# A change to a kernel

A Trainium2 kernel in Tile. Each change is traced through the code before it is run; then its result is given, and at the end why.

## The inputs

From the reference program:

~~~python
D_MODEL = 1024
BATCH = 1
SEQ = 512
DEPTH = 2
CHUNK = 64
Q_BLOCK = 128
HEAD_DIM = 128
N_MIX_HEADS = D_MODEL // HEAD_DIM
MIX_WIDTH = N_MIX_HEADS * HEAD_DIM
A_HEADS = N_MIX_HEADS // 2
B_HEADS = N_MIX_HEADS - A_HEADS
C_HEADS = N_MIX_HEADS // 2
D_HEADS = N_MIX_HEADS - C_HEADS
A_HALF = HEAD_DIM // 2
A_W = A_HEADS * HEAD_DIM
B_W = B_HEADS * HEAD_DIM
C_W = C_HEADS * HEAD_DIM
D_W = D_HEADS * HEAD_DIM
CONV_W = 4
ROPE_THETA = 10000.0
RMS_EPS = 1e-6
PLE_DIM = 256
N_GROUPS = 4
EXPERTS_PER_GROUP = 4
N_EXPERTS = N_GROUPS * EXPERTS_PER_GROUP
TOP_K_IN_GROUP = 2
EXPERT_FF = D_MODEL // 2
EVEN_SPLITS = (A_W, A_W, A_W, B_W, B_W, B_W, B_W, B_HEADS, B_HEADS)
ODD_SPLITS = (C_W, C_W, C_W, C_W, C_HEADS, C_HEADS, D_W, D_W, D_W, D_HEADS)
EVEN_IN = sum(EVEN_SPLITS)
ODD_IN = sum(ODD_SPLITS)
kernel_name = 'hybrid_chunk_causal_trunk'
_first_inputs = setup_inputs
_narrow_inputs = setup_inputs
~~~

The reference program's inputs, by name, type and shape:

~~~text
x: float32 [1, 512, 1024]
p: float32 [2, 1, 512, 256]
norm_mix: float32 [2, 1024]
norm_ffn: float32 [2, 1024]
norm_final: float32 [1024]
ab_w_in: float32 [1, 1024, 3592]
ab_w_out: float32 [1, 1024, 1024]
a_lam_q1: float32 [1, 64]
a_lam_k1: float32 [1, 64]
a_lam_q2: float32 [1, 64]
a_lam_k2: float32 [1, 64]
a_subln: float32 [1, 128]
b_conv: float32 [1, 4, 1024]
b_igate_bias: float32 [1, 4]
b_fgate_bias: float32 [1, 4]
b_norm: float32 [1, 128]
cd_w_in: float32 [1, 1024, 3596]
cd_w_out: float32 [1, 1024, 1024]
c_conv: float32 [1, 4, 1536]
c_a_log: float32 [1, 4]
c_dt_bias: float32 [1, 4]
c_norm: float32 [1, 128]
d_fgate_bias: float32 [1, 4]
moe_w_group: float32 [2, 1024, 4]
moe_b_group: float32 [2, 4]
moe_w_router: float32 [2, 1024, 16]
moe_b_router: float32 [2, 16]
moe_w_gate: float32 [2, 16, 1024, 512]
moe_w_up: float32 [2, 16, 1024, 512]
moe_w_down: float32 [2, 16, 512, 1024]
ple_w_gate: float32 [2, 1024, 1024]
ple_w_proj: float32 [2, 256, 1024]
~~~

## The kernel

This version passes the check below. Parts that the changes do not touch are left out, as marked.

~~~python
import math
from contextlib import ExitStack
import concourse.bass as bass
import concourse.tile as tile
from concourse import mybir
from concourse._compat import with_exitstack
F32 = mybir.dt.float32
F32R = mybir.dt.float32r
BF = mybir.dt.bfloat16
I32 = mybir.dt.int32
AF = mybir.ActivationFunctionType
OP = mybir.AluOpType
AX = mybir.AxisListType
S = 512
DM = 1024
T = 4
KD = 8
NH = 4
HD = 128
NE = 16
FF = 512
EPS = 1e-6
NEG = -1e30
NX = 7
C_ID, C_IOTA, C_I16, C_E128, C_ONE, C_PIDX, C_GLOB = 0, 128, 256, 272, 288, 289, 296
C_MT, C_CH, C_LT, C_SEL, C_LOAD = 296, 424, 552, 680, 896
C_MN, C_COS, C_SIN, C_EVEN = 1192, 1704, 2216, 1536
C_BAND, C_MP, C_MS, C_ODD, C_END = 2728, 3624, 3752, 1152, 3880
P_SUB, P_BN, P_CN, P_CB, P_CC, P_GE, P_GO, P_RB, P_END = 0, 1, 2, 3, 35, 83, 86, 89, 91
RINGS = (0, 1, 2, 1, 0, 2, 1, 0, 2, 1)
RAW, SPLIT, LOW, MORE = 3, 4, 4, 3
AHEAD = (2, 2)
RB = {"v": 4, "w": 8, "c0": 10, "c1": 10}
PB = {"m": 4, "w": 4}
ODD_ORDER = ["C0", "C1", "V", "D0", "C2", "C3", ("C0", "C1"), "D1", ("D0", "C2"), "D2", "D3", ("C3", "D1", "D2", "D3")]
EVEN_OUT = [(0, 1, 2, 3), (4, 5, 6, 7)]
def _head(name):
    return int(name[1]) + (NH if name[0] == "D" else 0)
def _outs(heads):
    return [("out", nh, heads[i], heads[i + 1]) for nh in range(2) for i in range(0, len(heads), 2)]
def _layer_units(layer):
    if layer == 0:
        u = [("T", 2, k) for k in range(4)] + [("gates", 0)]
        for n in range(NH):
            u += [("F", 0, n), ("F", 1, n)]
        u += [("T", 5, k) for k in range(4)] + [("T", 6, k) for k in range(4)]
        for n in range(NH):
            u += [("F", 3, n), ("F", 4, n)]
        for heads in EVEN_OUT:
            u += _outs(heads)
    else:
        u = [("gates", 1)]
        for o in ODD_ORDER:
            if o == "V":
                u += [("T", 8, k) for k in range(4)]
            elif isinstance(o, tuple):
                u += _outs([_head(n) for n in o])
            else:
                u += [("F", i, int(o[1])) for i in ((0, 1, 2, 3) if o[0] == "C" else (6, 7))]
    if len(u) % 2:
        u += [("pad",)]
    u += [("router", layer), ("p", layer), ("pp", 0), ("pp", 1)]
    for e in range(NE + 1):
        u += [(m, e, k) if e < NE else ("pad",) for m in ("gate", "up") for k in range(4)]
        u += [("down", e - 1, k) if e else ("pad",) for k in range(4)]
    for nh in range(2):
        u += [("pg", nh, k) for k in range(4)]
    return u
UNITS = _layer_units(0) + _layer_units(1)
FIRST = [UNITS.index(("router", l)) // 2 + 2 for l in range(2)]
@with_exitstack
def tile_hybrid_trunk(ctx, tc, x, wst, gains, small, lam, cst, out, stop=None):
    nc = tc.nc
    def pool_(name, bufs, **k):
        return tc.tile_pool(name=name, bufs=bufs, reuse_waits="tile", **k)
    const = ctx.enter_context(pool_("const", 1))
    st = ctx.enter_context(pool_("st", 2))
    dram = ctx.enter_context(tc.tile_pool(name="dram", bufs=1, space=bass.MemoryType.DRAM))
    mm = nc.tensor.matmul
    act = nc.scalar.activation
    stt = nc.vector.scalar_tensor_tensor
    ts = nc.vector.tensor_scalar
    tt = nc.vector.tensor_tensor
    nc.scalar.preload_act_table_set("natural_log_exp_and_others")
    h = const.tile([128, T, DM], F32, name="h")
    sm = const.tile([128, P_END], F32, name="sm")
    cs = const.tile([128, C_GLOB], F32, name="cs")
    ident = cs[:, C_ID:C_ID + 128]
    iota = cs[:, C_IOTA:C_IOTA + 128]
    epsc = const.tile([128, 1], F32, name="epsc")
    nc.vector.memset(epsc, EPS)
    onesm = const.tile([128, 128], F32, name="onesm")
    nc.vector.memset(onesm, 1.0)
    onesb = const.tile([128, 128], BF, name="onesb")
    nc.vector.memset(onesb, 1.0)
    identb = const.tile([128, 128], BF, name="identb")
    maskc = const.tile([128, 128], BF, name="maskc")
    maskq = const.tile([128, 128], BF, name="maskq")
    ltri = const.tile([128, 128], BF, name="ltri")
    sel = const.tile([36, NH, 128], F32R, name="sel")
    class W:
        psum = None
        banks = {}
        ring = ""
        xtp = None
        pos = 0
        next = 0
        loaded = {}
        more = None
        rings = None
        turn = 0
    rawp = ctx.enter_context(pool_("rawp", RAW))
    wp = ctx.enter_context(pool_("wp", SPLIT))
    gp = ctx.enter_context(pool_("gp", 1))
    xt = [None, None]
    def room(cx):
        W.xtp = cx.enter_context(pool_("xt", 1))
    def transposed():
        xt[:] = [W.xtp.tile([128, KD, S], F32R, name="xt" + i) for i in "hl"]
    def banks(cx, **n):
        W.psum = cx.enter_context(pool_("psum", 1, space=bass.MemoryType.PSUM))
        W.banks = n
        W.ring = "w"
    def pm(shape):
        return W.psum.tile(shape, F32, name="m", bufs=W.banks["m"])
    def pw(shape):
        n = W.ring if W.ring in W.banks else "w"
        return W.psum.tile(shape, F32, name=n, bufs=W.banks[n])
    def gain_bc(i):
        g = gp.tile([128, DM], F32, name="gbc")
        nc.sync.dma_start(out=g, in_=gains[i:i + 1, :].to_broadcast([128, DM]))
        return g
    def load(src, eng=None, pool=None):
        ring = pool or rawp
        if W.rings and not pool:
            ring = W.rings[W.turn % len(W.rings)]
            W.turn += 1
        r = ring.tile([128, 2, 1024], F32, name="raw")
        (eng or nc.sync).dma_start(out=r, in_=src)
        return r
    def split(src, a=None):
        hi = wp.tile([128, 1024], F32R, name="whi")
        nc.scalar.copy(hi, src)
        lo = wp.tile([128, 1024], F32R, name="wlo")
        nc.vector.tensor_sub(lo, src, hi.bitcast(F32))
        if a:
            return (hi.rearrange("p (a b) -> p a b", a=a), lo.rearrange("p (a b) -> p a b", a=a))
        return hi, lo
    def ahead(eng=None, pool=None):
        c = W.next
        W.loaded[c] = load(wst[c], eng, pool)
        W.next += 1
    def load_x(t):
        nc.sync.dma_start(out=h[:, t, :], in_=x[t * 128:(t + 1) * 128, :])
    load_x(0)
    nc.sync.dma_start(out=cs, in_=cst[:, :C_GLOB])
    gain = gain_bc(0)
    ahead()
    for t in range(1, T):
        load_x(t)
    nc.sync.dma_start(out=sm, in_=small)
    nc.vector.tensor_copy(identb, ident)
    def unit(kind, a=None):
        while UNITS[W.pos][0] == "pad":
            W.pos += 1
        assert UNITS[W.pos][0] == kind, (UNITS[W.pos], kind)
        c, half = divmod(W.pos, 2)
        if c not in W.loaded:
            W.next = c
            ahead()
        W.pos += 1
        return split(W.loaded[c][:, half, :], a)
    def mm3(ps, l, r, start, stop):
        mm(ps, l[0], r[0], start=start, stop=False)
        mm(ps, l[0], r[1], start=False, stop=False)
        mm(ps, l[1], r[0], start=False, stop=stop)
    def norm_tile(pool, t, gbc, xn=None):
        ss = st.tile([128, 2], F32, name="nss", bufs=4)
        if xn is None:
            xn = pool.tile([128, DM], F32, name="xn")
        act(xn, h[:, t, :], AF.Square, accum_out=ss[:, 0:1])
        act(ss[:, 1:2], ss[:, 0:1], AF.Ln, bias=epsc, scale=1.0 / DM)
        act(ss[:, 0:1], ss[:, 1:2], AF.Exp, scale=-0.5)
        stt(xn, h[:, t, :], ss[:, 0:1], gbc, op0=OP.mult, op1=OP.mult)
        return xn
    def to_T(src, t):
        for half in range(2):
            ps = pw([128, 4, 128])
            for d in range(4):
                k = 4 * half + d
                nc.tensor.transpose(ps[:, d, :], src[:, k * 128:(k + 1) * 128], ident)
            o = (slice(None), slice(4 * half, 4 * half + 4), slice(t * 128, (t + 1) * 128))
            nc.scalar.copy(xt[0][o], ps)
            nc.vector.tensor_sub(xt[1][o], ps, xt[0][o].bitcast(F32))
    def proj_f(w, parts=1):
        ps = pm([128, S])
        for i in range(parts):
            c = slice(i * S // parts, (i + 1) * S // parts)
            for k in range(KD):
                mm3(ps[:, c], (w[0][:, k, :], w[1][:, k, :]), (xt[0][:, k, c], xt[1][:, k, c]), k == 0, k == KD - 1)
        return ps
    def proj_t(emit):
        ps = [pm([128, 512]) for _ in range(T)]
        for i in range(4):
            w = unit("T", 2)
            for t in range(T):
                c = slice(t * 128, (t + 1) * 128)
                for j in range(2):
                    k = 2 * i + j
                    mm3(ps[t], (xt[0][:, k, c], xt[1][:, k, c]), (w[0][:, j, :], w[1][:, j, :]), k == 0, k == 7)
        for t in range(T):
            emit(t, ps[t])
    def values(v):
        def emit(t, ps):
            for n in range(NH):
                nc.scalar.copy(v[n][:, t, :HD], ps[:, n * 128:(n + 1) * 128])
        proj_t(emit)
    def conv_silu(tmp, ps, wcol, o, scale=1.0):
        acc = tmp()
        act(acc, ps, AF.Copy, scale=sm[:, wcol + 3:wcol + 4])
        for j in range(1, 4):
            stt(acc[:, j:], ps[:, :S - j], sm[:, wcol + 3 - j:wcol + 4 - j], acc[:, j:], op0=OP.mult, op1=OP.add)
        e = tmp()
        nc.gpsimd.tensor_scalar(e, acc, -80.0, None, op0=OP.max)
        act(e, e, AF.Exp, scale=-1.0)
        act(e, e, AF.Ln, bias=1.0)
        act(e, e, AF.Exp, scale=-1.0)
        stt(o, acc, scale, e, op0=OP.mult, op1=OP.mult)
    def rows_split(r, rows):
        nc.vector.memset(r.bitcast(F32), 0.0)
        nc.scalar.copy(r[0:4, :], rows)
        nc.vector.tensor_sub(r[32:36, :], rows, r[0:4, :].bitcast(F32))
    def bcast(rows, n, which=None):
        ps = pw([128, S])
        mm(ps, (sel if which is None else which)[:, n, :], rows, start=True, stop=True)
        return ps
    def log_sigmoid_rows(r4, ps, r0, bias):
        f, a = r4(), r4()
        ts(f, ps[r0:r0 + 4, :], bias, None, op0=OP.add)
        ts(a, f, -1.0, None, op0=OP.mult)
        tt(a, a, f, op=OP.max)
        act(a, a, AF.Exp, scale=-1.0)
        act(a, a, AF.Ln, bias=1.0)
        stt(f, f, 0.0, a, op0=OP.min, op1=OP.subtract)
        return f, a
    def cols_of(c, rows):
        ps = pw([128, T, NH])
        for t in range(T):
            nc.tensor.transpose(ps[:, t, :], rows[:, t * 128:(t + 1) * 128], ident[:4, :4])
        nc.vector.tensor_copy(c, ps)
    def mean_ln(tmp, src, scale):
        sq = tmp()
        act(sq, src, AF.Square)
        ps = pw([128, S])
        mm(ps, onesm, sq, start=True, stop=True)
        l = tmp()
        act(l, ps, AF.Ln, bias=epsc, scale=scale)
        return l
    def out_proj(mix):
        m = len(mix)
        for nh in range(2):
            w = [unit("out", 2) for _ in range(m // 2)]
            for t in range(T):
                c = slice(t * 128, (t + 1) * 128)
                ps = pm([128, 512])
                for j in range(m):
                    x_, w_ = mix[j], w[j // 2]
                    mm3(ps, (x_[0][:, c], x_[1][:, c]), (w_[0][:, j % 2, :], w_[1][:, j % 2, :]), j == 0, j == m - 1)
                r = slice(nh * 512, (nh + 1) * 512)
                tt(h[:, t, r], h[:, t, r], ps, op=OP.add)
    def softmax_block(p, ps, n):
        nm = st.tile([128, 4], F32, name="nm", bufs=6)
        nc.vector.reduce_max(nm[:, 0:1], ps[:, :n], axis=AX.X)
        ts(nm[:, 1:2], nm[:, 0:1], -1.0, None, op0=OP.mult)
        act(p[:, :n], ps[:, :n], AF.Exp, bias=nm[:, 1:2], accum_out=nm[:, 2:3])
        nc.vector.reciprocal(nm[:, 3:4], nm[:, 2:3])
        return p, nm[:, 3:4]
    def put_T(wt, p, i):
        ps = pw([128, 4, 128])
        for j in range(i + 1):
            nc.tensor.transpose(ps[:, j, :], p[:, j * 128:(j + 1) * 128], ident)
        nc.scalar.copy(wt[:, :i + 1, i * 128:(i + 1) * 128], ps[:, :i + 1, :])
    def put_Tj(wt, p, i):
        ps = pw([128, 4, 128])
        for j in range(i + 1):
            nc.tensor.transpose(ps[:, j, :], p[:, j * 128:(j + 1) * 128], ident)
        for j in range(i + 1):
            nc.scalar.copy(wt[j][:, i * 128:(i + 1) * 128], ps[:, j, :])
    def pv(v, wt):
        o = pw([128, S])
        for j in range(T):
            w = wt[j] if isinstance(wt, list) else wt[:, j]
            mm(o[:, j * 128:], v[:, j, :HD], w[:, j * 128:], start=(j == 0), stop=(j == T - 1))
        return o
    yrow = dram.tile([NE * 128 + 1, DM], F32, name="yrow")
    xrow = dram.tile([S, DM], F32, name="xrow")
    def norm_T(g, more=None):
        with pool_("np", 4) as np_:
            xns = [norm_tile(np_, t, g) for t in range(T)]
            transposed()
            for t, xn in enumerate(xns):
                to_T(xn, t)
            if more:
                more(np_)
    def masks(pool):
        c2 = pool.tile([128, C_LOAD], F32, name="c2", bufs=1)
        nc.gpsimd.dma_start(out=c2, in_=cst[:, C_MT:C_MT + C_LOAD])
        nc.vector.tensor_copy(maskq, c2[:, 0:128])
        nc.vector.tensor_copy(maskc, c2[:, 128:256])
        nc.vector.tensor_copy(ltri, c2[:, 256:384])
        nc.vector.tensor_copy(sel, c2[:36, 384:896].rearrange("p (h c) -> p h c", h=NH))
    def finish(pool, src, bufs=7):
        hi = pool.tile([128, S], F32R, name="mixh", bufs=bufs)
        lo = pool.tile([128, S], F32R, name="mixl", bufs=bufs)
        nc.scalar.copy(hi, src)
        nc.vector.tensor_sub(lo, src, hi.bitcast(F32))
        return hi, lo
    def even_mixer():
        with ExitStack() as cx:
            room(cx)
            banks(cx, m=5, w=3)
            norm_T(gain, masks)
            mp = cx.enter_context(pool_("mp", 2))
            xp = cx.enter_context(pool_("xp", 2))
            tmp = lambda: mp.tile([128, S], F32, name="tmp", bufs=8)
            ce = mp.tile([128, C_EVEN], F32, name="ce", bufs=1)
            nc.gpsimd.dma_start(out=ce, in_=cst[:, C_MN:C_MN + C_EVEN])
            mn, cosb, sinb = ce[:, 0:S], ce[:, S:2 * S], ce[:, 2 * S:3 * S]
            cosb = cosb[:, None, :].to_broadcast([128, 2, S])
            sinb = sinb[:, None, :].to_broadcast([128, 2, S])
            acol = mp.tile([128, T, NH], F32, name="acol", bufs=1)
            ecol = mp.tile([128, T, NH], F32, name="ecol", bufs=1)
            mrs = mp.tile([36, S], F32R, name="mrs", bufs=1)
            lmb = st.tile([128, 4], F32, name="lmb", bufs=1)
            sgain = st.tile([128, 1], F32, name="sgain", bufs=1)
            nlam = lmb[:, 2:3]
            lm = mp.tile([128, 4, 64], F32, name="lm", bufs=1)
            nc.gpsimd.dma_start(out=lm, in_=lam[None].to_broadcast([128, 4, 64]))
            lmt = mp.tile([128, 2, 64], F32, name="lmt", bufs=1)
            tt(lmt, lm[:, 0:4:2, :], lm[:, 1:4:2, :], op=OP.mult)
            nc.vector.reduce_sum(lmb[:, 0:2], lmt, axis=AX.X)
            act(lmb[:, 0:2], lmb[:, 0:2], AF.Exp)
            lam_init = 0.8 - 0.6 * math.exp(-0.3 * 0)
            stt(lmb[:, 2:3], lmb[:, 0:1], -1.0, lmb[:, 1:2], op0=OP.mult, op1=OP.add)
            ts(lmb[:, 2:3], lmb[:, 2:3], -lam_init, None, op0=OP.add)
            ts(sgain, sm[:, P_SUB:P_SUB + 1], 1.0 - lam_init, None, op0=OP.mult)
            va = [mp.tile([128, T, HD + 1], F32, name="v", bufs=6) for _ in range(NH)]
            values(va)
            gps = proj_f(unit("gates", 8))
            r4 = lambda: tmp()[0:4, :]
            lf, ar = log_sigmoid_rows(r4, gps, 32, sm[32:36, P_GE:P_GE + 1])
            fc = r4()
            one4 = cs[0:4, C_ONE:C_ONE + 1].to_broadcast([4, S])
            nc.vector.tensor_tensor_scan(fc, one4, lf, 0.0, op0=OP.mult, op1=OP.add)
            stt(ar, gps[0:4, :], sm[0:4, P_GE:P_GE + 1], fc, op0=OP.add, op1=OP.subtract)
            mr = r4()
            nc.vector.tensor_tensor_scan(mr, one4, ar, 0.0, op0=OP.mult, op1=OP.max)
            cols_of(acol, ar)
            em = lf
            tt(em, fc, mr, op=OP.add)
            ts(em, em, -85.0, None, op0=OP.max)
            act(em, em, AF.Exp, scale=-1.0)
            rows_split(mrs, mr)
            cols_of(ecol, em)
            mix = []
            for n in range(NH):
                qk = mp.tile([128, 2, S], F32, name="qk")
                for i in range(2):
                    ps = proj_f(unit("F", 8))
                    act(qk[:, i, :], ps, AF.Copy, scale=0.125 if i == 0 else 1.0)
                sw = mp.tile([128, 2, S], F32, name="sw", bufs=1)
                for q in range(4):
                    nc.gpsimd.dma_start(out=sw[q * 32:(q + 1) * 32], in_=qk[(q ^ 1) * 32:(q ^ 1) * 32 + 32])
                nc.gpsimd.tensor_tensor(sw, sw, sinb, op=OP.mult)
                tt(qk, qk, cosb, op=OP.mult)
                tt(qk, qk, sw, op=OP.add)
                wt = mp.tile([128, 4, S], F32, name="wt", bufs=1)
                for i in range(T):
                    nk = 128 * (i + 1)
                    pr = []
                    for m in range(2):
                        ps = pw([128, S])
                        r = slice(64 * m, 64 * m + 64)
                        mm(ps[:, :nk], qk[r, 0, i * 128:(i + 1) * 128], qk[r, 1, :nk], start=True, stop=False)
                        mm(ps[:, nk - 128:nk], identb, maskc, start=False, stop=True)
                        pr.append(softmax_block(tmp(), ps, nk))
                    c1 = st.tile([128, 1], F32, name="c1", bufs=4)
                    tt(c1, pr[1][1], nlam, op=OP.mult)
                    ts(pr[1][0][:, :nk], pr[1][0][:, :nk], c1, None, op0=OP.mult)
                    stt(pr[0][0][:, :nk], pr[0][0][:, :nk], pr[0][1], pr[1][0][:, :nk], op0=OP.mult, op1=OP.add)
                    put_T(wt, pr[0][0], i)
                o = pv(va[n], wt)
                l = mean_ln(tmp, o, 1.0 / HD)
                act(l, l, AF.Exp, scale=-0.5)
                stt(l, o, sgain, l, op0=OP.mult, op1=OP.mult)
                mix.append(finish(xp, l))
            vb = [mp.tile([128, T, HD + 1], F32, name="v", bufs=6) for _ in range(NH)]
            for n in range(NH):
                nc.gpsimd.memset(vb[n][:, :, HD:], 1.0)
            values(vb)
            og = mp.tile([128, T, 512], F32, name="og", bufs=1)
            proj_t(lambda t, ps: ts(og[:, t, :], ps, -80.0, None, op0=OP.max))
            act(og, og, AF.Exp, scale=-1.0)
            act(og, og, AF.Ln, bias=1.0)
            act(og, og, AF.Exp, scale=-1.0)
            mixb = []
            for n in range(NH):
                qk = mp.tile([128, 2, S], F32, name="qk")
                q, k = qk[:, 0, :], qk[:, 1, :]
                conv_silu(tmp, proj_f(unit("F", 8)), P_CB + 4 * n, q)
                conv_silu(tmp, proj_f(unit("F", 8)), P_CB + 4 * (NH + n), k, HD ** -0.5)
                if n == NH - 1:
                    out_proj(mix)
                mb = bcast(mrs, n)
                at = mp.tile([128, 4, S], F32, name="wt", bufs=1)
                for j in range(T):
                    c = slice(j * 128, S)
                    stt(at[:, j, c], mb[:, c], acol[:, j, n:n + 1], mn[:, :S - j * 128], op0=OP.subtract, op1=OP.max)
                    act(at[:, j, c], at[:, j, c], AF.Exp, scale=-1.0)
                    ps = pw([128, S])
                    mm(ps[:, c], k[:, j * 128:(j + 1) * 128], q[:, c], start=True, stop=True)
                    tt(at[:, j, c], at[:, j, c], ps[:, c], op=OP.mult)
                nd = [pw([128, 2, HD + 1]) for _ in range(2)]
                for t in range(T):
                    for j in range(t + 1):
                        mm(nd[t // 2][:, t % 2, :], at[:, j, t * 128:(t + 1) * 128], vb[n][:, j, :],
                           start=(j == 0), stop=(j == t))
                dn = st.tile([128, 2, T], F32, name="dn")
                for i in range(2):
                    act(dn[:, 0, 2 * i:2 * i + 2], nd[i][:, :, HD], AF.Abs)
                tt(dn[:, 0, :], dn[:, 0, :], ecol[:, :, n], op=OP.max)
                nc.vector.reciprocal(dn[:, 0, :], dn[:, 0, :])
                o = tmp()
                o3 = o.rearrange("p (t d) -> p t d", t=T)
                sq = tmp()
                for t in range(T):
                    c = slice(t * 128, (t + 1) * 128)
                    ts(o[:, c], nd[t // 2][:, t % 2, :HD], dn[:, 0, t:t + 1], None, op0=OP.mult)
                    act(sq[:, c], o[:, c], AF.Square, accum_out=dn[:, 1, t:t + 1])
                act(dn[:, 1, :], dn[:, 1, :], AF.Ln, bias=epsc, scale=1.0 / HD)
                act(dn[:, 1, :], dn[:, 1, :], AF.Exp, scale=-0.5)
                for t in range(T):
                    stt(o3[:, t, :], o3[:, t, :], dn[:, 1, t:t + 1], og[:, t, n * 128:(n + 1) * 128],
                        op0=OP.mult, op1=OP.mult)
                ps = pw([128, T, 128])
                for t in range(T):
                    nc.tensor.transpose(ps[:, t, :], o3[:, t, :], ident)
                ps = ps.rearrange("p t d -> p (t d)")
                hi = xp.tile([128, S], F32R, name="mixh", bufs=7)
                lo = xp.tile([128, S], F32R, name="mixl", bufs=7)
                bn = sm[:, P_BN:P_BN + 1]
                act(hi, ps, AF.Copy, scale=bn)
                stt(lo, ps, bn, hi.bitcast(F32), op0=OP.mult, op1=OP.subtract)
                mixb.append((hi, lo))
            out_proj(mixb)
    def odd_mixer():
        with ExitStack() as cx:
            room(cx)
            banks(cx, **PB)
            norm_T(gain_bc(2))
            mp = cx.enter_context(pool_("mp", 2))
            xp = cx.enter_context(pool_("xp", 2))
            tmp = lambda: mp.tile([128, S], F32, name=W.ring, bufs=RB[W.ring])
            co = mp.tile([128, C_ODD], F32, name="co", bufs=1)
            nc.gpsimd.dma_start(out=co, in_=cst[:, C_BAND:C_BAND + C_ODD])
            band = lambda i: co[:, 128 * i:128 * i + 128][:, None, :].to_broadcast([128, T, 128])
            mpos = co[:, C_MP - C_BAND:C_MP - C_BAND + 128]
            mstr = co[:, C_MS - C_BAND:C_MS - C_BAND + 128]
            idb = ident[:, None, :].to_broadcast([128, T, 128])
            q3 = lambda a: a.rearrange("p (c i) -> p c i", c=T)
            blk = lambda a, c: a[:, c * 128:(c + 1) * 128]
            bcol = mp.tile([128, T, NH], F32, name="bcol", bufs=1)
            betc = mp.tile([128, T, NH], F32, name="betc", bufs=1)
            ktc = mp.tile([128, T, NH], F32, name="ktc", bufs=1)
            brs = mp.tile([36, S], F32R, name="brs", bufs=1)
            crs = mp.tile([36, S], F32R, name="crs", bufs=1)
            gps = proj_f(unit("gates", 8), 2)
            r4 = lambda: tmp()[0:4, :]
            one4 = cs[0:4, C_ONE:C_ONE + 1].to_broadcast([4, S])
            ea = st.tile([4, 1], F32, name="ea", bufs=1)
            act(ea, sm[0:4, P_GO + 1:P_GO + 2], AF.Exp)
            sp, sa = r4(), r4()
            ts(sp, gps[0:4, :], sm[0:4, P_GO:P_GO + 1], None, op0=OP.add)
            ts(sa, sp, -1.0, None, op0=OP.mult)
            tt(sa, sa, sp, op=OP.max)
            act(sa, sa, AF.Exp, scale=-1.0)
            act(sa, sa, AF.Ln, bias=1.0)
            stt(sp, sp, 0.0, sa, op0=OP.max, op1=OP.add)
            ts(sp, sp, ea, -1.0, op0=OP.mult, op1=OP.mult)
            for c in range(T):
                nc.vector.tensor_tensor_scan(blk(sa, c), blk(one4, c), blk(sp, c), 0.0, op0=OP.mult, op1=OP.add)
            cols_of(bcol, sa)
            rows_split(brs, sa)
            be = r4()
            ts(be, gps[32:36, :], -80.0, None, op0=OP.max)
            act(be, be, AF.Exp, scale=-1.0)
            act(be, be, AF.Ln, bias=1.0)
            act(be, be, AF.Exp, scale=-1.0)
            cols_of(betc, be)
            act(ktc, bcol, AF.Exp)
            tt(ktc, ktc, betc, op=OP.mult)
            lf, fc = log_sigmoid_rows(r4, gps, 64, sm[64:68, P_GO:P_GO + 1])
            nc.vector.tensor_tensor_scan(fc, one4, lf, 0.0, op0=OP.mult, op1=OP.subtract)
            rows_split(crs, fc)
            mix = {}
            def mixer_c(o_, n):
                q, k, v = tmp(), tmp(), tmp()
                pt = 1 if n else 2
                conv_silu(tmp, proj_f(unit("F", 8), pt), P_CC + 4 * n, q)
                conv_silu(tmp, proj_f(unit("F", 8), pt), P_CC + 4 * (NH + n), k)
                conv_silu(tmp, proj_f(unit("F", 8), pt), P_CC + 4 * (2 * NH + n), v)
                gc = tmp()
                nc.scalar.copy(gc, proj_f(unit("F", 8)))
                for src, sc in ((q, HD ** -0.5), (k, 1.0)):
                    l = mean_ln(tmp, src, 1.0)
                    act(l, l, AF.Exp, scale=-0.5)
                    stt(src, src, sc, l, op0=OP.mult, op1=OP.mult)
                bb = bcast(brs, n)
                dc = st.tile([128, 2, T], F32, name="dc")
                nc.vector.tensor_copy(dc[:, 0, :], bb[:, 127::128])
                tt(dc[:, 1, :], dc[:, 0, :], bcol[:, :, n], op=OP.subtract)
                act(dc, dc, AF.Exp)
                gn, gt, qd = tmp(), tmp(), tmp()
                for c in range(T):
                    stt(blk(gn, c), blk(bb, c), bcol[:, c, n:n + 1], mstr, op0=OP.subtract, op1=OP.max)
                    stt(blk(gt, c), blk(bb, c), bcol[:, c, n:n + 1], mpos, op0=OP.subtract, op1=OP.min)
                act(qd, bb, AF.Exp)
                act(gn, gn, AF.Exp, scale=-1.0)
                act(gt, gt, AF.Exp)
                tt(qd, qd, q, op=OP.mult)
                col = lambda a: a[:, :, None].to_broadcast([128, T, 128])
                ps = pw([128, T, 128])
                for c in range(T):
                    nc.tensor.transpose(ps[:, c, :], blk(k, c), ident)
                kt = tmp()
                nc.scalar.copy(q3(kt), ps)
                ps = pw([128, T, 128])
                for c in range(T):
                    nc.tensor.transpose(ps[:, c, :], blk(v, c), ident)
                vt = tmp()
                nc.scalar.copy(q3(vt), ps)
                ps = pw([128, T, 128])
                for c in range(T):
                    mm(ps[:, c, :], blk(k, c), blk(k, c), start=True, stop=True)
                for c in range(T):
                    stt(blk(gn, c), ps[:, c, :], betc[:, c, n:n + 1], blk(gn, c), op0=OP.mult, op1=OP.mult)
                ps = pw([128, T, 128])
                for c in range(T):
                    mm(ps[:, c, :], blk(k, c), blk(q, c), start=True, stop=True)
                tt(q3(gt), q3(gt), ps, op=OP.mult)
                ps = pw([128, T, 128])
                for c in range(T):
                    nc.tensor.transpose(ps[:, c, :], blk(gn, c), ident)
                at, ti, tv, xs = tmp(), tmp(), tmp(), tmp()
                nc.scalar.copy(q3(at), ps)
                tt(q3(ti), q3(gn), band(0), op=OP.mult)
                tt(q3(ti), q3(ti), idb, op=OP.add)
                ps = pw([128, T, 128])
                for c in range(T):
                    nc.tensor.transpose(ps[:, c, :], blk(ti, c), ident)
                nc.scalar.copy(q3(tv), ps)
                for i in range(1, 7):
                    ps = pw([128, T, 128])
                    for c in range(T):
                        mm(ps[:, c, :], blk(at, c), blk(ti, c), start=True, stop=True)
                    tt(q3(xs), ps, band(i), op=OP.mult)
                    if i < 6:
                        ps = pw([128, T, 128])
                        for c in range(T):
                            mm(ps[:, c, :], blk(tv, c), blk(xs, c), start=True, stop=True)
                        tt(q3(ti), q3(ti), ps, op=OP.add)
                    ps = pw([128, T, 128])
                    for c in range(T):
                        mm(ps[:, c, :], blk(xs, c), blk(tv, c), start=True, stop=True)
                    tt(q3(tv), q3(tv), ps, op=OP.add)
                u, w, tb = tmp(), tmp(), tmp()
                tt(q3(tb), q3(tv), col(betc[:, :, n]), op=OP.mult)
                ps = pw([128, T, 128])
                for c in range(T):
                    mm(ps[:, c, :], blk(tb, c), blk(vt, c), start=True, stop=True)
                nc.scalar.copy(q3(u), ps)
                tt(q3(tv), q3(tv), col(ktc[:, :, n]), op=OP.mult)
                ps = pw([128, T, 128])
                for c in range(T):
                    mm(ps[:, c, :], blk(kt, c), blk(tv, c), start=True, stop=True)
                nc.scalar.copy(q3(w), ps)
                kd = tmp()
                tt(q3(kd), q3(kt), col(dc[:, 1, :]), op=OP.mult)
                o = pw([128, T, 128])
                sn = None
                for c in range(T):
                    if c:
                        ps = pw([128, 128])
                        mm(ps, blk(w, c), sn, start=True, stop=True)
                        tt(blk(u, c), blk(u, c), ps, op=OP.subtract)
                        mm(o[:, c, :], sn, blk(qd, c), start=True, stop=False)
                    mm(o[:, c, :], blk(u, c), blk(gt, c), start=(c == 0), stop=True)
                    if c < T - 1:
                        ps = pw([128, 128])
                        mm(ps, blk(kd, c), blk(u, c), start=True, stop=True)
                        s2 = mp.tile([128, 128], F32, name="state")
                        if c:
                            stt(s2, sn, dc[:, 0, c:c + 1], ps, op0=OP.mult, op1=OP.add)
                        else:
                            nc.vector.tensor_copy(s2, ps)
                        sn = s2
                oo = o.rearrange("p c i -> p (c i)")
                l = mean_ln(tmp, oo, 1.0 / HD)
                e = tmp()
                nc.gpsimd.tensor_scalar(e, gc, -80.0, None, op0=OP.max)
                act(e, e, AF.Exp, scale=-1.0)
                act(e, e, AF.Ln, bias=1.0)
                stt(e, l, 0.5, e, op0=OP.mult, op1=OP.add)
                act(e, e, AF.Exp, scale=-1.0)
                stt(e, oo, sm[:, P_CN:P_CN + 1], e, op0=OP.mult, op1=OP.mult)
                tt(e, e, gc, op=OP.mult)
                mix[o_] = finish(xp, e, 5)
            def mixer_d(o_, n, vd):
                q, k = tmp(), tmp()
                act(q, proj_f(unit("F", 8)), AF.Copy, scale=HD ** -0.5)
# ... lines 621 to 634 left out
            for o in ODD_ORDER:
                W.ring = {"V": "v", "C0": "c0", "C1": "c1", "C2": "c0", "C3": "c1"}.get(o, "w")
                if o == "V":
                    vd = [q3(tmp()) for _ in range(NH)]
# ... lines 639 to 645 left out
    zero = const.tile([128, DM // 128], F32, name="zero")
    nc.vector.memset(zero, 0.0)
    nc.gpsimd.dma_start(out=yrow[NE * 128:, :].rearrange("o (p d) -> (o p) d", p=128), in_=zero)
    def moe(cx, low, layer):
        lowp = low.enter_context(pool_("low", LOW))
        kp_ = cx.enter_context(pool_("kp", 1, side="right"))
        W.more = cx.enter_context(pool_("more", MORE, side="right"))
        cw = kp_.tile([128, 2, T], F32, name="cw")
        rowi = kp_.tile([128, 2, T], I32, name="rowi")
        exi = kp_.tile([1, 8], I32, name="exi")
        exf = kp_.tile([1, 8], F32, name="exf")
        toki = kp_.tile([128, NE], I32, name="toki")
        tokx = kp_.tile([128, NX], F32, name="tokx")
        tokn = kp_.tile([128, 1], I32, name="tokn")
        cnt = kp_.tile([128, 1], F32, name="cnt")
        xloc = kp_.tile([128, 2, T], F32, name="xloc")
        pj = kp_.tile([128, T, DM], F32, name="pj")
        banks(cx, m=4, w=4)
        def gather(idx):
            xg = kp_.tile([128, DM], F32, name="xg", bufs=2)
            nc.gpsimd.indirect_dma_start(out=xg, out_offset=None, in_=xrow,
                                         in_offset=bass.IndirectOffsetOnAxis(ap=idx, axis=0))
            return xg
        with ExitStack() as rx:
            rp = rx.enter_context(pool_("ro", 1))
            room(rx)
            wr = unit("router", 8)
# ... lines 673 to 675 left out
            for t, xn in enumerate(xns):
                to_T(xn, t)
                nc.gpsimd.dma_start(out=xrow[t * 128:(t + 1) * 128, :], in_=xn)
            ps = pm([128, S])
            for half in range(2):
# ... lines 681 to 683 left out
            rl = rp.tile([20, S], F32, name="rl")
# ... lines 685 to 688 left out
            lg = rp.tile([128, T, 20], F32, name="lg")
# ... lines 690 to 692 left out
            def first_max(v, w, ii, name, one=None):
                m = rp.tile([128, T], F32, name=name + "m")
                nc.vector.reduce_max(m, v, axis=AX.X)
                b = lambda a: a[:, :, None].to_broadcast([128, T, w])
                o = rp.tile([128, T, w], F32, name=name + "o")
                tt(o, v, b(m), op=OP.is_equal)
                tt(o, o, ii, op=OP.mult)
                f = rp.tile([128, T], F32, name=name + "f")
# ... lines 701 to 707 left out
            pen = rp.tile([128, T, 4], F32, name="pen")
            ts(pen, go, -NEG, NEG, op0=OP.mult, op1=OP.add)
            ev = rp.tile([128, T, NE], F32, name="ev")
            tt(ev.rearrange("p t (g e) -> p t g e", g=4), lg[:, :, 4:20].rearrange("p t (g e) -> p t g e", g=4),
               pen[:, :, :, None].to_broadcast([128, T, 4, 4]), op=OP.add)
            o12 = rp.tile([128, 2, T, NE], F32, name="o12")
            m1, o1 = first_max(ev, NE, i16, "a", o12[:, 0])
            ev2 = rp.tile([128, T, NE], F32, name="ev2")
            stt(ev2, o1, 3 * NEG, ev, op0=OP.mult, op1=OP.add)
            m2, o2 = first_max(ev2, NE, i16, "b", o12[:, 1])
            ob = rp.tile([128, T, NE], BF, name="ob")
# ... lines 719 to 726 left out
            wb = rp.tile([128, 2, 2, T, NE], BF, name="wb")
            wx = rp.tile([128, 2, 2, T, NX], BF, name="wx")
# ... lines 729 to 733 left out
            om = rp.tile([128, 2, T, NE], F32, name="om", bufs=3)
            pos = rp.tile([128, 2, T], F32, name="pos")
            tt(om, o12, bj(pp[:, :T, :]), op=OP.mult)
            nc.vector.reduce_sum(pos, om, axis=AX.X)
            def tokens(at, w, n):
                wh = rp.tile([128, 2, T, 128], BF, name="wh")
                tp = pw([128, n])
                for t in range(T):
                    for j in range(2):
                        ts(wh[:, j, t, :], iota, at[:, j, t:t + 1], None, op0=OP.is_equal)
                        for m in range(2):
                            mm(tp, wh[:, j, t, :], w[:, j, m, t, :], start=(t + j + m == 0), stop=(t == T - 1 and j + m == 2))
                return tp
            nc.vector.tensor_copy(toki, tokens(pos, wb, NE))
            xg = [gather(toki[:, e:e + 1]) for e in range(2)]
            tot = rp.tile([128, NE], F32, name="tot")
            nc.vector.tensor_copy(tot, pp[:, T, :])
            ext = rp.tile([128, 2, NE], F32, name="ext")
# ... lines 752 to 756 left out
            xe = rp.tile([1, 8, NE], F32, name="xe")
# ... lines 758 to 763 left out
            rb = rp.tile([128, NE], F32, name="rb")
            tt(rb, ext[:, 1, :], ext[:, 0, :], op=OP.subtract)
            ts(rb, rb, 128.0, -128.0, op0=OP.mult, op1=OP.add)
            sums = rp.tile([128, 2, 2, T], F32, name="sums")
            for i, a in enumerate((e128, rb)):
                om = rp.tile([128, 2, T, NE], F32, name="om", bufs=3)
                tt(om, o12, a[:, None, None, :].to_broadcast([128, 2, T, NE]), op=OP.mult)
                nc.vector.reduce_sum(sums[:, i], om, axis=AX.X)
            over = rp.tile([128, 2, T], F32, name="over")
            rowf = rp.tile([128, 2, T], F32, name="rowf")
# ... lines 774 to 781 left out
            eqx = rp.tile([128, 2, T, NX], F32, name="eqx")
# ... lines 783 to 785 left out
            ge = rp.tile([128, 2, T, NX], F32, name="ge")
# ... lines 787 to 789 left out
            slot = rp.tile([128, 2, T], F32, name="slot")
# ... lines 791 to 799 left out
            pt = rp.tile([128, T, 4], F32, name="pt")
            tt(pt, lg[:, :, 0:4], b4(gm), op=OP.subtract)
            act(pt, pt, AF.Exp)
            ptop = rp.tile([128, T], F32, name="ptop")
            nc.vector.reduce_sum(ptop, pt, axis=AX.X)
            nc.vector.reciprocal(ptop, ptop)
            ee = rp.tile([128, T], F32, name="ee")
            tt(ee, m2, m1, op=OP.subtract)
            act(ee, ee, AF.Exp)
            er = rp.tile([128, T], F32, name="er")
# ... lines 810 to 822 left out
        with pool_("wk", 2) as wk:
            def turned(xg, emit):
                for half in range(2):
                    ps = pw([128, 4, 128])
                    for d in range(4):
                        k = 4 * half + d
                        nc.tensor.transpose(ps[:, d, :], xg[:, k * 128:(k + 1) * 128], ident)
                    emit(slice(4 * half, 4 * half + 4), ps)
            def split_x(e, xg):
                eh = wk.tile([128, KD, 128], F32R, name="eh")
                el = wk.tile([128, KD, 128], F32R, name="el")
                def emit(k, ps):
                    nc.scalar.copy(eh[:, k, :], ps)
                    nc.vector.tensor_sub(el[:, k, :], ps, eh[:, k, :].bitcast(F32))
                turned(xg, emit)
                return eh, el
            def swiglu(g, u):
                s = wk.tile([128, FF], F32, name="sg")
                ts(s, g, -80.0, None, op0=OP.max)
                act(s, s, AF.Exp, scale=-1.0)
                act(s, s, AF.Ln, bias=1.0)
                act(s, s, AF.Exp, scale=-1.0)
                tt(s, s, g, op=OP.mult)
                tt(s, s, u, op=OP.mult)
                ps = pw([128, 4, 128])
                for f in range(4):
                    nc.tensor.transpose(ps[:, f, :], s[:, f * 128:(f + 1) * 128], ident)
                return ps
            def split_h(ps):
                hh = wk.tile([128, 4, 128], F32R, name="hh")
                hl = wk.tile([128, 4, 128], F32R, name="hl")
                nc.scalar.copy(hh, ps)
                nc.vector.tensor_sub(hl, ps, hh.bitcast(F32))
                return hh, hl
# ... lines 857 to 860 left out
            for e in range(NE + 1):
# ... lines 862 to 877 left out
                if e:
# ... lines 879 to 884 left out
                    y = wk.tile([128, DM], F32, name="y")
# ... lines 886 to 888 left out
            for _ in range(2):
                ahead(pool=W.more)
            with tc.issue_after(put.ins):
                nx = nc.values_load(exi[0:1, NX:NX + 1], min_val=0, max_val=NX,
                                    skip_runtime_bounds_check_because="1024 places fill at most 7 further blocks")
            with tc.For_i(0, nx, 1) as xi:
                ex = nc.sync.value_load(exi[0:1, bass.ds(xi, 1)], min_val=0, max_val=NE - 1)
                xgx = gather(tokn)
                eq = wk.tile([128, NX], F32, name="eq", bufs=1)
                ef = wk.tile([128, 1], F32, name="ef", bufs=1)
# ... lines 899 to 904 left out
                def part(c, i, a=None):
                    if c not in raw:
                        raw[c] = load(src(c), pool=rawp)
                    return split(raw[c][:, i, :], a)
# ... lines 909 to 925 left out
                y = wk.tile([128, DM], F32, name="y")
                for nh in range(2):
                    nc.scalar.copy(y[:, nh * 512:(nh + 1) * 512], yp[nh])
                sc = wk.tile([128, 2, 2, 128], F32, name="sc", bufs=1)
                scT = wk.tile([128, T, 128], F32, name="scT", bufs=1)
# ... lines 931 to 946 left out
    def ple(cx, layer, cw, rowi, pj):
        room(cx)
        mp = cx.enter_context(pool_("pl", 1))
        for t in range(T):
            for j in range(2):
                yg = mp.tile([128, DM], F32, name="yg", bufs=8)
                last = nc.gpsimd.indirect_dma_start(
                    out=yg, out_offset=None, in_=yrow,
                    in_offset=bass.IndirectOffsetOnAxis(ap=rowi[:, j, t:t + 1], axis=0))
# ... lines 956 to 958 left out
            to_T(h[:, t, :], t)
        with tc.issue_after(last.ins):
            for _ in range(AHEAD[layer]):
                ahead(nc.gpsimd)
        for nh in range(2):
            w = [unit("pg", 2) for _ in range(4)]
            for t in range(T):
# ... lines 966 to 970 left out
                s = mp.tile([128, 512], F32, name="sg", bufs=3)
# ... lines 972 to 978 left out
    def finish_h():
        for t in range(T):
            nc.sync.dma_start(out=out[t * 128:(t + 1) * 128, :], in_=h[:, t, :])
    for layer in range(2):
        (odd_mixer if layer else even_mixer)()
        if stop == f"mix{layer}":
            return finish_h()
        with ExitStack() as cx:
            with ExitStack() as low:
                r = moe(cx, low, layer)
            ple(cx, layer, *r)
        if stop == f"ple{layer}":
            return finish_h()
    with pool_("np", 2) as np_:
        g = gain_bc(4)
        for t in range(T):
            nc.sync.dma_start(out=out[t * 128:(t + 1) * 128, :], in_=norm_tile(np_, t, g))
def _constants():
    import numpy as np
    c = np.zeros((128, C_END), np.float32)
    p = np.arange(128)[:, None]
# ... lines 1000 to 1025 left out
def _pack(i):
    import numpy as np
    f = {k: np.asarray(v) for k, v in i.items()}
    widths = {0: (512,) * 7 + (4, 4), 1: (512,) * 4 + (4, 4) + (512,) * 3 + (4,)}
# ... lines 1030 to 1090 left out
_NAMES = ["x", "wst", "gains", "small", "lam", "cst"]
def kernel(**inputs):
    import numpy as _np
    import concourse.bacc as _bacc
    import concourse.tile as _tile
    from concourse import mybir as _mybir
    from concourse.bass_utils import run_bass_kernel_spmd as _run
    packed = _pack(inputs)
    nc = _bacc.Bacc("TRN2", target_bir_lowering=False, num_devices=1)
    arrays, args = {}, []
    for name in _NAMES:
        a = _np.ascontiguousarray(packed[name])
        arrays[f"in_{name}_dram"] = a
        args.append(nc.dram_tensor(f"in_{name}_dram", a.shape, _mybir.dt.from_np(a.dtype), kind="ExternalInput").ap())
    args.append(nc.dram_tensor("out_0_dram", (S, DM), F32, kind="ExternalOutput").ap())
    with _tile.TileContext(nc) as tc:
        tile_hybrid_trunk(tc, *args)
    r = _run(nc, [arrays], core_ids=[0])
    return r.results[0]["out_0_dram"].reshape(1, S, DM)
~~~

## The check

Each version is built for the chip and then run in the instruction-level simulator with its race detector on. The run must end, and the outputs must be finite and agree with the reference within bounds. A version can fail by a data race, a semaphore race, a deadlock, NaN or inf, wrong values, a read of memory that it has not written, or a refusal by the build. The simulator fills memory that was never written with NaN and refuses most reads of bytes that still belong to an earlier tile. Tile gives a tile its slot at its first write; tiles of one tag take their slots in the order in which the code first writes them, while other ready work may be reordered; a deadlock over slots is found when the kernel is built.

## Change 1, to the kernel above

~~~diff
--- before.py
+++ after.py
@@ -30,7 +30,7 @@
 RINGS = (0, 1, 2, 1, 0, 2, 1, 0, 2, 1)
 RAW, SPLIT, LOW, MORE = 3, 4, 4, 3
 AHEAD = (2, 2)
-RB = {"v": 4, "w": 8, "c0": 10, "c1": 10}
+RB = {"v": 4, "w": 6, "c0": 7, "c1": 7}
 PB = {"m": 4, "w": 4}
 ODD_ORDER = ["C0", "C1", "V", "D0", "C2", "C3", ("C0", "C1"), "D1", ("D0", "C2"), "D2", "D3", ("C3", "D1", "D2", "D3")]
 EVEN_OUT = [(0, 1, 2, 3), (4, 5, 6, 7)]
@@ -457,6 +457,8 @@
         with ExitStack() as cx:
             room(cx)
             banks(cx, **PB)
+            nq = cx.enter_context(pool_("nq", 1)).tile([128, 256], F32, name="nq")
+            nc.vector.memset(nq[:,0:1],0.0)
             norm_T(gain_bc(2))
             mp = cx.enter_context(pool_("mp", 2))
             xp = cx.enter_context(pool_("xp", 2))
~~~

### Trace

1. Hunk 1 alters `RB`: tag "w" goes from 8 to 6 slots, "c0" and "c1" from 10 to 7. `RB` is read in `odd_mixer` by `tmp = lambda: mp.tile([128, S], F32, name=W.ring, bufs=RB[W.ring])`, so the SBUF tags of pool `mp` are touched and no PSUM tag. Hunk 2 adds pool "nq" with one tile [128, 256] F32 (1024 bytes per partition) in `odd_mixer`, and a VectorE memset of its first column.

2. Hunk 2. Who reads `nq`? No printed line does. The memset writes one fp32 column in SBUF with 128 partitions, a legal VectorE operand. Its VectorE neighbours are the end of layer 0 and the first `norm_tile`; the latter does not touch these bytes. The pool is entered on `cx` after `room` and `banks`, and "np" opens and closes inside it, so nesting holds. For space, `mp` loses 2 + 3 + 3 tiles of 2048 bytes, 16384 bytes, against 1024 added. During "np" only 1024 bytes are new. This closes.

3. Which ring does a C head use? The loop sets `W.ring` to "c0" for "C0" and "C2", "c1" for "C1" and "C3". The calls to `mixer_c` are among the left-out lines, but the names match. So every `tmp()` in a C head draws on 7 slots. In PSUM, `pw` finds "c0" absent from `W.banks` and falls back to "w", 4 banks, unchanged.

4. Early part of `mixer_c`, counted at first writes. First convolution: acc, e, q, which is 3, then q alone remains. Second: q, acc, e, k, which is 4. Third: q, k, acc, e, v, which is 5. Then gc: q, k, v, gc, 4. `mean_ln`: sq is the fifth; its matmul reads it before l is written, so at most 6 are held. These fit in 7.

5. `gn`, `gt`, `qd`: with q, k, v, gc, the count reaches 7 exactly. All slots are taken when `nc.scalar.copy(q3(kt), ps)` comes. Does kt block for ever? v has one remaining use, the transposes `nc.tensor.transpose(ps[:, c, :], blk(v, c), ident)`, which need only v, ident and a PSUM bank. That is other ready work and may pass the blocked copy. PSUM "w" then holds at most kt's and v's banks, `bb` being finished after its readers. So v can release and kt gets its slot.

6. `vt`: held are q, k, gc, gn, gt, qd, kt, 7. q and k are last read by the `blk(k, c), blk(k, c)` and `blk(k, c), blk(q, c)` matmuls, which do not need vt. Their two PSUM tiles with v's make three of four banks. They can run, q and k release, and vt gets a slot. After it: gc, gn, gt, qd, kt, vt, 6.

7. `at`: `nc.scalar.copy(q3(at), ps)` is the seventh. Next first write: `tt(q3(ti), q3(gn), band(0), op=OP.mult)`. Can anything release before it?
 - gn is read by this same instruction, so it is held until that finishes.
 - gc is read at the end, by `nc.gpsimd.tensor_scalar(e, gc, ...)` and `tt(e, e, gc, ...)`.
 - gt and qd are read by the `o` matmuls. gt with u needs tv, hence ti; qd needs `sn`, which comes from u.
 - kt is read with tv, and again for kd.
 - vt is read with tb, which comes from tv.
 - at is read with ti in the loop `for i in range(1, 7)`.
 Every holder waits on ti, and ti waits for a slot.

8. Could a different order rescue it? First writes of one tag keep code order, so at precedes ti. Even ignoring that order, at the loop's first trip `tt(q3(xs), ps, band(i), ...)` needs gc, gt, qd, kt, vt, at, ti, tv, xs all live: 9 tiles against 7 slots. The count is the same on a middle trip and at i = 6, where xs and tv are still in use. Old `RB` of 10 covers 9.

9. Tag "w" at 6: the gate prelude holds sp and sa, then be, then f, a, fc, within 6 by the printed lines. `mixer_d` is partly left out, so its count under 6 is not settled here. With `rows_split` and `cols_of` drawing no "w" SBUF tiles, nothing more turns up.

10. Weighing: nothing races, because Tile orders reuse by waits, and hunk 2 is harmless. The fault met first, on every schedule, is the "c0" ring in head C0: ti needs an eighth slot while seven tiles wait on it. A cycle over slots is found when the kernel is built, so the forecast is a deadlock.

Verdict before the run: it deadlocks (chance of passing: 3 in 100).

### Result

The version deadlocked.

~~~text
DeadlockException: Deadlock detected!
Tile gbc_13091 (needed by I-13092, InstDMACopy from kernel.py::131) is waiting for a slot of tag 'gbc' (without tag= or offset=, a tile's tag is its name) of pool 'gp' (bufs=1); all of that tag's slots are held by gbc_9212.
Tile c0_6763 (needed by I-6767, InstTensorTensor from kernel.py::558) is waiting for a slot of tag 'c0' (without tag= or offset=, a tile's tag is its name) of pool 'mp' (bufs=7); all of that tag's slots are held by c0_6658, c0_6713, c0_6714, c0_6715, c0_6733, c0_6740, c0_6762.
Tile raw_8713 (needed by I-8714, InstDMACopy from kernel.py::139) is waiting for a slot of tag 'raw' (without tag= or offset=, a tile's tag is its name) of pool 'rawp' (bufs=3); all of that tag's slots are held by raw_8174, raw_8494, raw_8564.
Tile m_8055 (needed by I-8056, InstMatmult from kernel.py::174) is waiting for a slot of tag 'm' (without tag= or offset=, a tile's tag is its name) of pool 'psum' (bufs=4); all of that tag's slots are held by m_7645, m_7687, m_7727, m_7770.
Tile whi_8458 (needed by I-8459, InstTensorCopy from kernel.py::143) is waiting for a slot of tag 'whi' (without tag= or offset=, a tile's tag is its name) of pool 'wp' (bufs=4); all of that tag's slots are held by whi_8051, whi_8093, whi_8133, whi_8176.
If the tiles on a line above must be live at the same time, raise bufs= for their tag or give some of them another tag.
  line 1108, in kernel: with _tile.TileContext(nc) as tc:
~~~

## Trying a fix

Steps 7 and 8 hold: `c0_6763` is `ti`, wanted by I-6767 at line 558, and the seven holders end with `c0_6762`, `at`. The shrunken `RB` set it off; step 8's nine tiles set the repair's size, for "c1" alike.

~~~diff
--- before.py
+++ after.py
@@ -31,5 +31,5 @@
 RAW, SPLIT, LOW, MORE = 3, 4, 4, 3
 AHEAD = (2, 2)
-RB = {"v": 4, "w": 6, "c0": 7, "c1": 7}
+RB = {"v": 4, "w": 6, "c0": 9, "c1": 9}
 PB = {"m": 4, "w": 4}
 ODD_ORDER = ["C0", "C1", "V", "D0", "C2", "C3", ("C0", "C1"), "D1", ("D0", "C2"), "D2", "D3", ("C3", "D1", "D2", "D3")]
~~~

In code order a C head holds eight tiles at `ti`, nine at `xs`, and at most eight afterwards, so nine slots close the cycle. The three rings are still four tiles smaller than before the change, 8192 bytes per partition against 1024 for `nq`. The open risk is "w" at 6: `mixer_d` is partly left out, and a list of four tiles for `put_Tj` with `q`, `k` and a softmax tile could reach that bound. Chance of passing: 62 in 100.

The patched version passed the check.

The run confirms that nine slots for "c0" and "c1" let the C heads through, and that "w" at 6 serves `mixer_d`, which the try could only guess at; the version was not run on a chip. It does not show that nine is the least. The patch cures the fault for the check and gives back two of the three slots cut from each C ring. The `nq` hunk was never tested alone.

## Why change 1 failed

The deciding rule comes from the message: a tile waits for a slot of its tag, and all are held. Tiles of one tag are first written in code order, so no later tile can take the place of the waiting one. Before the change, ten slots in each C ring covered the need with one to spare. The build's other waits (gbc, raw, m, whi) are likely work queued behind this one.

On a chip. The build stops while the instructions are being ordered, so no program exists and nothing reaches a chip.

The trace in hindsight. The forecast was right, by the right cause. Step 7 decided it, and step 8's count of nine at the first trip agrees with the code.

Two steps are false in part. Step 8 says that the count is the same at `i = 6`, and the try took step 8 over whole. At that write of `xs`, the matmul before it has made the last reads of `at` and `ti`, so seven tiles are in use, and `xs` already has its slot. The first trip sets the need, so the nine slots of the try are not affected. Step 9 says "the gate prelude holds sp and sa, then be, then f, a, fc". `lf, fc = log_sigmoid_rows(r4, gps, 64, ...)` returns f and a, so fc is a, and there is no third tile.

Step 9 left `mixer_d` under 6 slots open because of left-out lines. The failing run did not settle it, but the patched version keeps "w" at 6 and passes. Step 3 took the ring names from the loop with the calls unseen; the message confirms c0.

To carry over. When `bufs` of a tag is cut, list the tiles of that tag still to be read at each new first write, counting an operand read by that same instruction; if they fill every slot and all wait on the new tile, the build deadlocks.
